# A change to a kernel

A Trainium2 kernel in raw Bass for eight cores. Each change is traced through the code before it is run; then its result is given, and at the end why.

## The inputs

From the reference program:

~~~python
D_MODEL = 1024
BATCH = 4
SEQ = 4096
DEPTH = 1
GRID_W = 64
HEAD_DIM = 64
D_ATTN = D_MODEL // 2
N_Q_HEADS = D_ATTN // HEAD_DIM
N_KV_HEADS = 2
Q_PER_KV = N_Q_HEADS // N_KV_HEADS
D_KV = N_KV_HEADS * HEAD_DIM
Q_BLOCK = 128
ROPE_THETA = 10000.0
AXIS_DIM = HEAD_DIM // 2
N_FREQ = AXIS_DIM // 2
D_LRU = D_MODEL // 2
LRU_BLOCKS = 8
LRU_BLOCK_W = D_LRU // LRU_BLOCKS
LRU_C = 8.0
CONV_W = 4
CONV_PAD = (2, 1)
N_DIR = 2
D_MIX = D_ATTN + D_LRU
D_IN = D_ATTN + 2 * D_KV + 2 * D_LRU
D_FF = 4 * D_MODEL
D_PLE = 256
NORM_EPS = 1e-6
def setup_inputs(seed: int = 0) -> dict:
    key = jax.random.key(seed)
    ks = jax.random.split(key, 24)
    f32 = jnp.float32
    nrm = lambda k, shape, s: jax.random.normal(k, shape, f32) * s
    gain = lambda k, shape: 1.0 + 0.02 * jax.random.normal(k, shape, f32)
    u = jax.random.uniform(ks[12], (DEPTH, N_DIR, D_LRU), f32, 0.9, 0.999)
    a0 = u ** (1.0 / LRU_C)
    lam = jnp.log(a0) - jnp.log1p(-a0)
    return {
        "x": nrm(ks[0], (BATCH, SEQ, D_MODEL), 1.0),
        "p": nrm(ks[1], (DEPTH, BATCH, SEQ, D_PLE), 1.0),
        "mix_norm": gain(ks[2], (DEPTH, D_MODEL)),
        "w_in": nrm(ks[3], (DEPTH, D_MODEL, D_IN), D_MODEL ** -0.5),
        "q_norm": gain(ks[4], (DEPTH, HEAD_DIM)),
        "k_norm": gain(ks[5], (DEPTH, HEAD_DIM)),
        "conv_w": nrm(ks[6], (DEPTH, CONV_W, D_LRU), CONV_W ** -0.5),
        "conv_b": nrm(ks[7], (DEPTH, D_LRU), 0.01),
        "lru_wa": nrm(ks[8], (DEPTH, N_DIR, LRU_BLOCKS, LRU_BLOCK_W, LRU_BLOCK_W), LRU_BLOCK_W ** -0.5),
        "lru_ba": nrm(ks[9], (DEPTH, N_DIR, D_LRU), 0.01),
        "lru_wx": nrm(ks[10], (DEPTH, N_DIR, LRU_BLOCKS, LRU_BLOCK_W, LRU_BLOCK_W), LRU_BLOCK_W ** -0.5),
        "lru_bx": nrm(ks[11], (DEPTH, N_DIR, D_LRU), 0.01),
        "lru_lambda": lam,
        "attn_out_norm": gain(ks[13], (DEPTH, D_ATTN)),
        "lru_out_norm": gain(ks[14], (DEPTH, D_LRU)),
        "w_out": nrm(ks[15], (DEPTH, D_MIX, D_MODEL), D_MIX ** -0.5),
        "mlp_norm": gain(ks[16], (DEPTH, D_MODEL)),
        "w_up": nrm(ks[17], (DEPTH, D_MODEL, D_FF), D_MODEL ** -0.5),
        "w_down": nrm(ks[18], (DEPTH, D_FF, D_MODEL), D_FF ** -0.5),
        "ple_norm": gain(ks[19], (DEPTH, D_MODEL)),
        "w_ple_gate": nrm(ks[20], (DEPTH, D_MODEL, D_MODEL), D_MODEL ** -0.5),
        "w_ple_proj": nrm(ks[21], (DEPTH, D_PLE, D_MODEL), D_PLE ** -0.5),
        "final_norm": gain(ks[22], (D_MODEL,)),
    }
~~~

## The kernel

This version passes the check below. Parts that the changes do not touch are left out, as marked.

~~~python
import numpy as np
import concourse.bass as bass
import concourse.mybir as mybir
from concourse.bass_utils import run_bass_kernel_spmd
F32 = mybir.dt.float32
BF16 = mybir.dt.bfloat16
ALU = mybir.AluOpType
AF = mybir.ActivationFunctionType
AX = mybir.AxisListType
D = 1024
S_FULL = 4096
TOK = 2048
D_IN = 1792
D_FF = 4096
EPS = 1e-6
N_CORES = 8
SCALE = 64 ** -0.5
TABLES = {"ln": "natural_log_exp_and_others", "tanh": "exp_and_others", "gelu": "gelu_and_others", "sqrt": "sqrt_and_others"}
P_MIX, P_MLP, P_PLE, P_CONV, P_CONVB, P_LBA, P_LBX, P_LAM, P_AG, P_LG, P_FG = 0, 8, 16, 24, 44, 48, 56, 64, 72, 76, 80
M_NB, M_TMP, M_THI, M_TLO, M_HBA, M_HBX, M_HCL = 16, 17, 24, 44, 64, 72, 80
class T:
    def __init__(self, nc, name, ncols, dt, at):
        self.ap = nc.alloc_sbuf_tensor_at(name, [128, ncols], dt, offset=at)[:, :]
        self.pstep = self.ap.ap[0][0]
        self.ncols = ncols
    def v(self, off, dims, p0=0, np_=128):
        return bass.AP(self.ap.tensor, self.ap.offset + p0 * self.pstep + off,
                       [[self.pstep, np_]] + [list(d) for d in dims])
    def c(self, lo, hi, p0=0, np_=128):
        return self.v(lo, [[1, hi - lo]], p0, np_)
    def full(self):
        return self.c(0, self.ncols)
    def rev(self, off, n):
        return self.v(off + n - 1, [[-1, n]])
class Place:
    def __init__(self, nc, at, end):
        self.nc, self.at, self.end = nc, at, end
    def take(self, name, ncols, dt):
        t = T(self.nc, name, ncols, dt, self.at)
        self.at += (ncols * (4 if dt == F32 else 2) + 63) // 64 * 64
        assert self.at <= self.end, (name, self.at, self.end)
        return t
class Count:
    def __init__(self, sem):
        self.sem, self.n = sem, 0
    def on(self, inst):
        inst.then_inc(self.sem, 1)
        self.n += 1
        return self.n
NIT = 512
GATES = [(cc_, 1, 3 - j_) if j_ < 4 else (cc_, 0, j_ - 4) for cc_ in range(4) for j_ in range(6)]
CONV_OF = [4 * cc_ + j_ if j_ < 4 else 4 * cc_ + 7 - j_ for cc_ in range(4) for j_ in range(6)]
N_SET = 6
ROOTS = 4
STEPS = [("conv", 0), ("conv", 1)]
for g_ in range(24):
    STEPS += [("gate", g_, 0), ("gate", g_, 1)]
    c_ = {0: 4 * (g_ // 6) + 3 if g_ >= 6 else 2, 1: 3 if g_ < 6 else None, 2: 4 * (g_ // 6) + 4, 3: 4 * (g_ // 6) + 5,
          5: 4 * (g_ // 6) + 6}.get(g_ % 6)
    if c_ is not None and c_ < 16:
        STEPS.append(("conv", c_))
STEP = {s_: k_ for k_, s_ in enumerate(STEPS)}
PAIR_OF = [(4, 0, 2, 6)[k_ % 4] for k_ in range(len(STEPS))]
def tail_units(tb):
    us = [("assq", tb), ("gap", 4.3)]
    us += [("out", tb, d) for d in range(8)]
    us += [("gap", 1.5)]
    us += [("up", tb, j) for j in range(4)] + [("hssq", tb, 0)] + [("up", tb, j) for j in range(4, 32)]
    us += [("down", tb, d, part) for d in range(8) for part in range(4)]
    us += [("gap", 3.0), ("hssq", tb, 1), ("pgate", tb, 0)]
    for d in range(1, 8):
        us += [("pgate", tb, d), ("proj", tb, d - 1)]
    us += [("proj", tb, 7), ("gap", 2.5), ("hssq", tb, 2)]
    return us
COST = {"lssq": 2.0, "assq": 0.86, "out": 1.72, "hssq": 1.72, "up": 1.72, "down": 1.72, "pgate": 1.72, "proj": 0.43}
def added(tb, k):
    return tb < 2 or (tb == 2 and k == 0)
def squares_until(tb, k):
    return sum(1 if added(t_, k) else 8 for t_ in range(tb + 1))
EMPTIES = {"lssq": "a", "assq": "a", "out": "d", "hssq": "a", "up": "a", "down": "d", "pgate": "d", "proj": "d", "qp": "d", "qt": "d"}
# ... lines 81 to 87 stand in the diff
    tot_, sum_ = sum(costs_), 0.0
    for u_, c_ in zip(us_, costs_):
# ... lines 90 to 98 stand in the diff
N_DOWN = sum(1 for u_ in REST if u_[0] == "down")
LAST = (REST[:4] + FOURTH[:1] + REST[4:N_DOWN] + FOURTH[1:5] + REST[N_DOWN:-1] + FOURTH[5:9] + REST[-1:] + FOURTH[9:])
BESIDE = {u_ for s_ in SLOTS for u_ in s_}
UNITS = [u_ for s_ in SLOTS for u_ in s_] + LAST
USE, EMPTIED, BANK, USE_BEFORE = {}, [], [], []
for i_, u_ in enumerate(UNITS):
    if u_[0] in EMPTIES:
        if u_[0] in ("down", "qp") and u_[-1]:
            USE[u_] = USE[u_[:-1] + (0,)]
            continue
        USE[u_] = k_ = len(EMPTIED)
        e_ = EMPTIES[u_[0]]
        EMPTIED.append((e_, 1 + sum(1 for x_, _ in EMPTIED if x_ == e_)))
        if i_ < len(UNITS) - len(LAST):
            BANK.append(6 + k_ % 2)
        else:
            BANK.append((6, 7, 0, 1, 2, 3)[k_ % 6])
        USE_BEFORE.append(max([j_ for j_ in range(k_) if BANK[j_] == BANK[k_]] + [-1]))
ROOT = {u_: i_ + 1 for i_, u_ in enumerate(u_ for u_ in UNITS if u_[0] in ("assq", "hssq"))}
def piece_of(u):
    at = {"out": 0, "up": 2, "down": 10, "pgate": 18}
    if u[0] not in at:
        return None
    return 20 * u[1] + at[u[0]] + (u[2] if u[0] == "down" else u[2] // 4)
PIECES = []
LAST_USE = {}
for u_ in UNITS:
    if piece_of(u_) is not None:
        if piece_of(u_) not in PIECES:
            PIECES.append(piece_of(u_))
        LAST_USE[piece_of(u_)] = USE[u_]
N_RING = 3
RING = {p_: (i_ % N_RING, i_ // N_RING + 1) for i_, p_ in enumerate(PIECES)}
def build_program():
    nc = bass.Bass("TRN2", target_bir_lowering=False)
    def din(name, shape):
        return nc.dram_tensor(name, list(shape), F32, kind="ExternalInput").ap()
    xT_d = din("xT", [D, S_FULL])
    pT_d = din("pT", [256, TOK])
    w_in = din("w_in", [D, D_IN])
    ropeC = din("ropeC", [S_FULL, 64])
    ropeS = din("ropeS", [S_FULL, 64])
    gqk = din("gqk", [1, 256])
    prm_d = din("prm", [128, 96])
    wbd_d = din("wbd", [16 * 128, 128])
    wst_d = din("wst", [20 * 128, 4096])
    w_proj = din("w_proj", [128, 2048])
    out_d = nc.dram_tensor("out", [D, TOK], F32, kind="ExternalOutput").ap()
    wqb_d = nc.dram_tensor("wqb", [128, 4096], BF16).ap()
    xb_d = nc.dram_tensor("xb", [3 * 128, 4096], BF16).ap()
    wbf_d = nc.dram_tensor("wbf", [20 * 128, 4096], BF16).ap()
    w_in_v = w_in.rearrange("(c p) n -> p c n", p=128)
    xT_v = xT_d.rearrange("(c p) n -> p c n", p=128)
    out_v = out_d.rearrange("(c p) n -> p c n", p=128)
    END = 229344
    K = Place(nc, 16512, END)
    identf = K.take("identf", 128, F32)
    identb = K.take("identb", 128, BF16)
    ones = K.take("ones", 128, BF16)
    onef = K.take("onef", 16, F32)
    prm = K.take("prm", 96, F32)
    gq = K.take("gq", 256, F32)
    misc = K.take("misc", 96, F32)
    thb = K.take("thb", 20, BF16)
    colQ = K.take("colQ", 16, F32)
    KT = [K.take(f"KT{i}", 512, BF16) for i in range(8)]
    VX = [K.take(f"VX{i}", 4 * 192, BF16) for i in range(8)]
    QT = [K.take(f"QT{i}", 4 * 512, BF16) for i in range(4)]
    WP = K.take("WP", 2048, BF16)
# ... lines 168 to 193 left out
    qnb = [A.take(f"qn{k}", 640, F32) for k in range(2)]
    t2b = [A.take(f"t2{k}", 640, F32) for k in range(2)]
    qrb = [A.take(f"qr{k}", 640, BF16) for k in range(2)] + [T(nc, "qr2", 640, BF16, dn_at)]
# ... lines 197 to 215 left out
    for i in range(N_SET):
# ... lines 217 to 219 left out
        LA.append(at_.take(f"la{i}", 1024, F32))
        LI.append(at_.take(f"li{i}", 1024, F32))
# ... lines 222 to 224 left out
    HB = C.take("HB", 2048, F32)
# ... lines 226 to 285 left out
    s_fp, s_fa, s_fd = sem("s_fp"), sem("s_fa"), sem("s_fd")
# ... lines 287 to 292 left out
    s_tq, s_sqq, s_ssf, s_srq, s_qnq, s_cpq, s_qrq = (sem("s_tq"), sem("s_sqq"), sem("s_ssf"), sem("s_srq"), sem("s_qnq"),
                                                      sem("s_cpq"), sem("s_qrq"))
# ... lines 295 to 308 left out
    with nc.Block() as block:
        @block.sync
        def _(e):
# ... lines 312 to 362 left out
            e.wait_ge(s_fp, USE["qt", 15] + 1)
            x_load(0)
            for n, w in enumerate(PIECES):
# ... lines 366 to 384 left out
        def _(e):
# ... lines 386 to 413 left out
            def rotate(t):
                blk, i, k = t // 4, t % 4, t % 2
                o, sl = with_q(blk), blk % 2
                sq_, qn, t2, qr = sqb[k], qnb[k], t2b[k], qrb[t % 3]
# ... lines 418 to 422 left out
                if o:
                    e.tensor_tensor(out=t2.v(0, [[256, 2], [32, 8], [1, 32]]), in0=qn.v(256, [[-256, 2], [32, 8], [1, 32]]),
                                    in1=GSq[sl].v(i * 64, [[32, 2], [0, 8], [1, 32]]), op=ALU.mult)
                q.on(e.tensor_tensor(out=t2.v(512, [[64, 2], [32, 2], [1, 32]]), in0=qn.v(576, [[-64, 2], [32, 2], [1, 32]]),
# ... lines 427 to 431 left out
                if o:
                    e.tensor_tensor(out=qr.v(0, [[32, 2], [64, 8], [1, 32]]), in0=sq_.v(0, [[256, 2], [32, 8], [1, 32]]),
                                    in1=t2.v(0, [[256, 2], [32, 8], [1, 32]]), op=ALU.add)
                e.tensor_tensor(out=qr.v(512, [[32, 2], [64, 2], [1, 32]]), in0=sq_.v(512, [[64, 2], [32, 2], [1, 32]]),
# ... lines 436 to 464 left out
            for k, s in enumerate(STEPS):
# ... lines 466 to 471 left out
            def lssq(tb):
                if tb == 0:
                    e.wait_ge(s_yg, 8)
                if tb >= 2:
                    e.wait_ge(s_fp, USE["lssq", tb - 2] + 1)
                for cc in range(4):
                    i_ = square(ylq[tb % 2].c(cc * 512, (cc + 1) * 512), YLF[cc].c(tb * 512, (tb + 1) * 512))
                i_.then_inc(s_ylq, 1)
            def qp(t, part):
                if part:
                    e.wait_ge(s_fd, EMPTIED[USE["qp", t, 0]][1])
                    square(sqf[t % 2].full(), qf[t % 2].full()).then_inc(s_sqq, 1)
            def qn(t):
                blk, i, k = t // 4, t % 4, t % 2
                e.wait_ge(s_tq, blk)
                e.wait_ge(s_qnq, t - 3)
                q.on(e.tensor_tensor(out=t2f[k].v(0, [[256, 2], [32, 8], [1, 32]]), in0=qnf[k].v(256, [[-256, 2], [32, 8], [1, 32]]),
                                     in1=tqS[blk - 1].v(i * 64, [[32, 2], [0, 8], [1, 32]]), op=ALU.mult))
                if t >= 7:
                    e.wait_ge(s_fp, USE["qt", t - 3] + 1)
                e.wait_ge(s_cpq, t - 3)
                e.wait_ge(q.sem, q.n)
                e.tensor_tensor(out=qrf[t % 3].v(0, [[32, 2], [64, 8], [1, 32]]), in0=sqf[k].v(0, [[256, 2], [32, 8], [1, 32]]),
                                in1=t2f[k].v(0, [[256, 2], [32, 8], [1, 32]]), op=ALU.add).then_inc(s_qrq, 1)
            def y_sq(u):
                if u >= 4:
                    e.wait_ge(s_fp, USE["assq", u // 4 - 1] + 1)
                e.wait_ge(s_y0, u + 1)
                square(ysq[u % 4].full(), y0[u % 4].full()).then_inc(s_ysq, 1)
            def h_sq(tb, d, k):
                if added(tb, k):
                    h_ = H[tb % 2].c(d * 512, (d + 1) * 512)
                    if d == 0:
                        q.on(square(sum_h.full(), h_))
                        return
                    q.on(square(sq_n[d % 2].full(), h_))
                    e.wait_ge(q.sem, q.n)
                    if d < 7:
                        q.on(e.tensor_tensor(out=sum_h.full(), in0=sum_h.full(), in1=sq_n[d % 2].full(), op=ALU.add))
                    else:
                        e.tensor_tensor(out=sum_b.full(), in0=sum_h.full(), in1=sq_n[d % 2].full(), op=ALU.add).then_inc(s_hs[k], 1)
                    return
                square(SQ_[tb].c(d * 512, (d + 1) * 512), H[tb % 2].c(d * 512, (d + 1) * 512)).then_inc(s_hs[k], 1)
            def out(tb, d):
                if d == 0:
                    if tb == 0:
                        e.wait_ge(s_yln, 16)
                    elif tb < 3:
                        e.wait_ge(s_fp, USE["hssq", tb - 1, 2] + 1)
                e.wait_ge(s_fd, EMPTIED[USE["out", tb, d]][1])
                h_sq(tb, d, 0)
            def up(tb, j):
                if j == 0:
                    if tb:
                        e.wait_ge(s_fp, USE["proj", tb - 1, 7] + 1)
                    e.dma_start(out=pb.v(0, [[512, 2], [1, 512]]),
                                in_=pT_d.rearrange("(c p) n -> p c n", p=128)[:, :, tb * 512:(tb + 1) * 512]).then_inc(d_pb, 16)
            def down(tb, d, part):
                if part == 3:
                    if d == 0:
                        e.wait_ge(s_fp, USE["hssq", tb, 0] + 1)
                    e.wait_ge(s_h2, 8 * tb + d + 1)
                    h_sq(tb, d, 1)
            def proj(tb, d):
                if d == 0:
                    e.wait_ge(s_fp, USE["hssq", tb, 1] + 1)
                e.wait_ge(s_h3, 8 * tb + d + 1)
                h_sq(tb, d, 2)
            def hssq(tb, k):
                if tb == 3 and k == 2:
                    e.wait_ge(s_r, ROOT["hssq", tb, 2])
# ... lines 543 to 549 stand in the diff
                for u in SLOTS[m] if m < PAIRS else []:
                    if u[0] in todo:
                        todo[u[0]](*u[1:])
            for u in LAST:
                if u[0] in todo:
                    todo[u[0]](*u[1:])
        @block.tensor
        def _(e):
            def mm(out, lhsT, rhs, start, stop):
                return e.matmul(out, lhsT=lhsT, rhs=rhs, start=start, stop=stop)
            def ssq(blk):
                e.wait_ge(s_sqx, blk + 1)
                if blk >= 5:
                    e.wait_ge(s_sqp, blk - 4)
                if blk:
                    e.wait_ge(s_col, blk)
                for c in range(8):
                    i_ = mm(PS(6, 0, [[1, 512]]), ones.full(), sqx.c(c * 512, (c + 1) * 512), c == 0, c == 7)
                i_.then_inc(s_ssq, 1)
            def cols(blk):
                e.wait_ge(s_l, blk + 1)
                for i in range(4):
                    i_ = mm(PS(6, i, [[1, 1]]), lb[blk % 2].c(i * 128, (i + 1) * 128, np_=1), onef.c(0, 1, np_=1), True, True)
                i_.then_inc(s_cpe, 1)
            def qk_transpose(t):
                e.wait_ge(s_qr, t + 1)
                if t >= 1:
                    e.wait_ge(s_qke, t)
                qr = qrb[t % 3]
                if with_q(t // 4):
                    for g in range(4):
                        e.transpose(out=PSB(7, g * 128, [[1, 128]]), in_=qr.c(g * 128, (g + 1) * 128), identity=identb.full())
                e.transpose(out=PSB(7, 512, [[1, 128]]), in_=qr.c(512, 640), identity=identb.full()).then_inc(s_qt, 1)
            def fm_group(blk, j, n):
                if n == 0:
                    e.wait_ge(s_winf, 8)
                if n == 4:
                    e.wait_ge(s_wing, 8)
                if n >= 2:
                    e.wait_ge(s_fme, n - 1)
                for c in range(8):
                    i_ = mm(PS(4 + n % 2, 0, [[1, 512]]), winf.c(c * 1024 + j * 128, c * 1024 + (j + 1) * 128),
                            xT[blk % 3].c(c * 512, (c + 1) * 512), c == 0, c == 7)
                i_.then_inc(s_fm, 1)
            def qkv(t):
                blk, i = t // 4, t % 4
                x_, b0 = xT[blk % 3], (t % 2) * 2
                if t == 0:
                    e.wait_ge(d_x0[0], 16)
                    e.wait_ge(d_x0[1], 16)
                elif i == 0:
                    e.wait_ge(d_xT[blk % 3], 16 * ((blk - 1) // 3 + 1))
                if t >= 2:
                    e.wait_ge(s_vx, t - 1)
                    e.wait_ge(s_qn, t - 1)
                for c in range(8):
                    if t == 0:
                        e.wait_ge(s_winq, c + 1)
                    if with_q(blk):
                        mm(PS(b0, 0, [[1, 512]]), x_.c(c * 512 + i * 128, c * 512 + (i + 1) * 128),
                           winq.c(c * 768, c * 768 + 512), c == 0, c == 7)
                    i_ = mm(PS(b0 + with_q(blk), 0, [[1, 256]]), x_.c(c * 512 + i * 128, c * 512 + (i + 1) * 128),
                            winq.c(c * 768 + 512, c * 768 + 768), c == 0, c == 7)
                i_.then_inc(s_qkv, 1)
            e.wait_ge(s_const, 1)
            ssq(0)
            qkv(0)
            cols(0)
            qkv(1)
            for n in range(4):
# ... lines 620 to 644 left out
            def qk(n):
# ... lines 646 to 648 left out
                if n == 128:
                    e.wait_ge(s_fd, EMPTIED[USE["qt", 15]][1])
# ... lines 651 to 682 left out
            def qp(t, part):
                u, blk, i = ("qp", t, part), t // 4, t % 4
# ... lines 685 to 692 left out
            def qt(t):
                u = ("qt", t)
# ... lines 695 to 700 left out
            def lssq(tb):
                u = ("lssq", tb)
# ... lines 703 to 707 left out
            def assq(tb):
                u = ("assq", tb)
# ... lines 710 to 731 left out
            def hssq(tb, k):
                u = ("hssq", tb, k)
# ... lines 734 to 742 left out
            def up(tb, j):
                u = ("up", tb, j)
# ... lines 745 to 752 left out
            def down(tb, d, part):
                u = ("down", tb, d, part)
# ... lines 755 to 775 left out
            def proj(tb, d):
                u = ("proj", tb, d)
# ... lines 778 to 784 left out
            todo = {"lssq": lssq, "assq": assq, "out": out, "hssq": hssq, "up": up,
                    "down": down, "pgate": pgate, "proj": proj, "qp": qp, "qt": qt}
# ... lines 787 to 804 left out
            for k, s in enumerate(STEPS):
# ... lines 806 to 835 left out
            for m in range(PAIRS):
# ... lines 837 to 841 left out
                for u in SLOTS[m]:
                    if u[0] in todo:
                        todo[u[0]](*u[1:])
                if m % 16 == 0:
                    pv(2 * m)
            for u in LAST:
                todo[u[0]](*u[1:])
        @block.scalar
        def _(e):
# ... lines 851 to 854 left out
            def table(*names):
                if not loaded or loaded[-1] not in names:
                    e.preload_act_table_set(TABLES[names[0]])
                    loaded.append(names[0])
            tmp = misc.c(M_TMP, M_TMP + 8)
            table("ln")
# ... lines 861 to 949 left out
                    logs(blk + 1)
                if t >= 4:
                    part2(t - 2)
                if t >= 24 and t % 2 == 0:
                    diagonals((t - 24) // 2)
            part2(30)
            part2(31)
            def gate(g, ty):
                cc, d, p = GATES[g]
                k, col = g % N_SET, d * 4 + cc
                if g >= N_SET:
                    e.wait_ge(s_scan, g - N_SET + 1)
                e.wait_ge(s_rp, STEP["gate", g, ty] + 1)
                table("tanh")
                act((LA, LI)[ty][k].full(), PB(("gate", g, ty)), AF.Tanh, scale=0.5,
                    bias=misc.c((M_HBA, M_HBX)[ty] + col, (M_HBA, M_HBX)[ty] + col + 1)).then_inc(s_ra, 1)
            def decay(g):
                cc, d, p = GATES[g]
                k, col = g % N_SET, d * 4 + cc
                table("tanh")
                e.wait_ge(s_ra, 2 * g + 1)
                act(LA[k].full(), LA[k].full(), AF.Exp, scale=misc.c(M_HCL + col, M_HCL + col + 1),
                    bias=misc.c(M_HCL + col, M_HCL + col + 1)).then_inc(s_aa, 1)
            def square(g):
                e.wait_ge(s_aa, g + 1)
                if g >= 3:
                    e.wait_ge(s_mul, g - 2)
                q.on(act(LR[g % 3].full(), LA[g % N_SET].full(), AF.Square))
                return q.n
            def root_of(g, n):
                e.wait_ge(q.sem, n)
                act(LR[g % 3].full(), LR[g % 3].full(), AF.Sqrt, scale=-0.25, bias=0.25).then_inc(s_sqt, 1)
            def roots(b):
                table("sqrt")
                g = ROOTS * b
                n = [square(g), square(g + 1)]
                for k in range(ROOTS):
                    root_of(g + k, n[k])
                    if k + 2 < ROOTS:
                        n.append(square(g + k + 2))
            gelu()
            e.wait_ge(s_msc, 1)
            for g in range(24):
                gate(g, 0)
                gate(g, 1)
                if g and g % ROOTS == 0:
                    roots(g // ROOTS - 1)
                decay(g)
            roots(24 // ROOTS - 1)
            def exp(n):
                e.wait_ge(s_qk, n + 1)
                if n == 0:
                    e.wait_ge(s_scan, 20)
                if n >= 4:
                    e.wait_ge(s_pv, n // 2 - 1)
                table("tanh", "ln")
                act(PT[n % 4].full(), PS(2 * (n % 2), 0, [[1, 1024]]), AF.Exp, scale=SCALE,
                    bias=misc.c(M_NB, M_NB + 1)).then_inc(s_exp, 1)
            def sums_out(u):
                e.wait_ge(s_pv, 16 * u + 16)
                if u >= 4:
                    e.wait_ge(s_yan, 4 * (u // 4))
                act(y0[u % 4].full(), PS(4, 0, [[1, 512]]), AF.Copy).then_inc(s_ua, 1)
            def lssq(tb):
                u = ("lssq", tb)
                table("ln")
                e.wait_ge(s_fp, USE[u] + 1)
                if tb >= 2:
                    e.wait_ge(s_yln, 4 * (tb - 1))
# ... lines 1019 to 1025 stand in the diff
                if t >= 6:
                    e.wait_ge(s_qnq, t - 5)
                q.on(act(ssf[k].c(8, 16), ssf[k].c(0, 8), AF.Ln, scale=1.0 / 64, bias=colQ.c(t, t + 1)))
                e.wait_ge(q.sem, q.n)
                act(ssf[k].c(16, 24), ssf[k].c(8, 16), AF.Exp, scale=-0.5).then_inc(s_srq, 1)
            def root(u, ri, scale, power):
                e.wait_ge(s_fp, USE[u] + 1)
                act(rr[ri % 2].full(), FB(u), AF.Ln, scale=scale, bias=EPS).then_inc(s_fa, 1)
                e.wait_ge(s_fa, EMPTIED[USE[u]][1])
                act(rr[ri % 2].full(), rr[ri % 2].full(), AF.Exp, scale=power).then_inc(s_r, 1)
            def assq(tb):
                table("ln")
                if tb == 0:
                    e.wait_ge(s_yln, 16)
                else:
                    e.wait_ge(s_fd, EMPTIED[USE["pgate", min(tb - 1, 1), 7]][1])
                root(("assq", tb), 0, 1.0 / 512, -0.5)
            def hssq(tb, k):
                table("ln")
                if k == 0 and tb:
                    e.wait_ge(s_o, 8 * tb)
                elif k == 1:
                    e.wait_ge(s_yan, 4 * tb + 4 if tb < 2 else 16)
                    if tb == 3:
                        e.wait_ge(s_fd, EMPTIED[USE["pgate", 2, 7]][1])
                elif k == 2:
                    e.wait_ge(s_fd, EMPTIED[USE["down", tb, 7, 3]][1])
                root(("hssq", tb, k), 1 + k, 1.0 / D, (-1.0, -0.5, -0.5)[k])
            def up(tb, j):
                m = 32 * tb + j
                e.wait_ge(s_fp, USE["up", tb, j] + 1)
                if m >= 2:
                    e.wait_ge(s_at, m - 1)
                act(rl[j % 2].full(), FB(("up", tb, j)), AF.Relu).then_inc(s_fa, 1)
            def h_bf(tb, gcol, d):
                act(HB_[tb].c(d * 512, (d + 1) * 512), H[tb % 2].c(d * 512, (d + 1) * 512), AF.Copy,
                    scale=prm.c(gcol + d, gcol + d + 1)).then_inc(s_hb, 1)
            def out_after(tb, d):
                if d == 0 and 0 < tb < 3:
                    e.wait_ge(s_fp, USE["pgate", tb - 1, 7] + 1)
                e.wait_ge(s_fd, EMPTIED[USE["out", tb, d]][1])
                h_bf(tb, P_MLP, d)
            def down_after(tb, d, part):
                if part == 3:
                    e.wait_ge(s_h2, 8 * tb + d + 1)
                    h_bf(tb, P_PLE, d)
            def pgate_after(tb, d):
                e.wait_ge(s_fd, EMPTIED[USE["pgate", tb, d]][1])
                table("tanh")
                act(gz[d % 2].full(), gz[d % 2].full(), AF.Tanh, scale=0.5).then_inc(s_gz, 1)
            def proj_after(tb, d):
# ... lines 1077 to 1083 stand in the diff
                if m < PAIRS:
                    exp(2 * m)
                if m and m % 16 == 0:
                    sums_out(m // 16 - 1)
                if m < PAIRS:
                    exp(2 * m + 1)
                for u in (SLOTS[m - 1] if m else []) + (LAST if m == PAIRS else []):
                    if before and before[0] in after:
                        after[before[0]](*before[1:])
                    if u[0] in todo:
                        todo[u[0]](*u[1:])
                    before = u
        @block.vector
        def _(e):
            q = Count(q_dve)
            def tt(out, in0, in1, op):
                return e.tensor_tensor(out=out, in0=in0, in1=in1, op=op)
            def ts(out, in0, s1, op0):
                return e.tensor_scalar(out=out, in0=in0, scalar1=s1, scalar2=None, op0=op0)
            def stt(out, in0, scalar, in1, op0, op1):
                return e.scalar_tensor_tensor(out=out, in0=in0, scalar=scalar, in1=in1, op0=op0, op1=op1)
            def sync(inst):
                e.wait_ge(q.sem, q.on(inst))
            e.wait_ge(d_prm, 32)
            ts(misc.c(M_HBA, M_HBA + 8), prm.c(P_LBA, P_LBA + 8), 0.5, ALU.mult)
            ts(misc.c(M_HBX, M_HBX + 8), prm.c(P_LBX, P_LBX + 8), 0.5, ALU.mult)
            q.on(e.tensor_copy(out=thb.full(), in_=prm.c(P_CONV, P_CONV + 20)))
            e.wait_ge(s_lam, 1)
            sync(ts(misc.c(M_HCL, M_HCL + 8), misc.c(M_TMP, M_TMP + 8), -4.0, ALU.mult))
            q.on(e.tensor_copy(out=misc.c(M_THI, M_THI + 20), in_=thb.full()))
            e.tensor_reduce(out=misc.c(M_TMP, M_TMP + 1), in_=gq.c(0, 64), axis=AX.X, op=ALU.max, apply_absolute_value=True)
            sync(e.tensor_reduce(out=misc.c(M_TMP + 1, M_TMP + 2), in_=gq.c(128, 192), axis=AX.X, op=ALU.max,
                                 apply_absolute_value=True))
            q.on(tt(misc.c(M_TLO, M_TLO + 20), prm.c(P_CONV, P_CONV + 20), misc.c(M_THI, M_THI + 20), ALU.subtract))
            sync(tt(misc.c(M_NB, M_NB + 1), misc.c(M_TMP, M_TMP + 1), misc.c(M_TMP + 1, M_TMP + 2), ALU.mult))
            ts(misc.c(M_NB, M_NB + 1), misc.c(M_NB, M_NB + 1), -8.0, ALU.mult).then_inc(s_msc, 1)
            def tabs(blk):
                sl = blk % 2
                e.wait_ge(d_tab[sl], 32 * (blk // 2 + 1))
                if blk >= 2:
                    e.wait_ge(s_qr, 4 * (blk - 1))
                tC, tS = tabC[sl].v(0, [[64, 4], [1, 64]]), tabS[sl].v(0, [[64, 4], [1, 64]])
                if with_q(blk):
                    tt(GCq[sl].v(0, [[64, 4], [1, 64]]), tC, gq.v(0, [[0, 4], [1, 64]]), ALU.mult)
                    tt(GSq[sl].v(0, [[64, 4], [1, 64]]), tS, gq.v(64, [[0, 4], [1, 64]]), ALU.mult)
                tt(GCk[sl].v(0, [[64, 4], [1, 64]]), tC, gq.v(128, [[0, 4], [1, 64]]), ALU.mult)
                tt(GSk[sl].v(0, [[64, 4], [1, 64]]), tS, gq.v(192, [[0, 4], [1, 64]]), ALU.mult).then_inc(s_tab, 1)
            def part1(t):
                o, k = with_q(t // 4), t % 2
                sq_, sst = sqb[k], sstb[k]
                e.wait_ge(s_sq, t + 1)
                if o:
                    e.tensor_reduce(out=sst.c(0, 8), in_=sq_.v(0, [[32, 8], [256, 2], [1, 32]]), axis=AX.XY, op=ALU.add)
                e.tensor_reduce(out=sst.c(8, 10), in_=sq_.v(512, [[32, 2], [64, 2], [1, 32]]), axis=AX.XY,
                                op=ALU.add).then_inc(s_ss, 1)
            def part2(t):
                blk, i, k = t // 4, t % 4, t % 2
                o, sl = with_q(blk), blk % 2
                b0 = (t % 2) * 2
                ko = 512 if o else 0
                sq_, qn, sst = sqb[k], qnb[k], sstb[k]
                e.wait_ge(s_srt, t + 1)
                if o:
                    tt(qn.v(0, [[256, 2], [32, 8], [1, 32]]), PS(b0, 0, [[256, 2], [32, 8], [1, 32]]),
                       sst.v(20, [[0, 2], [1, 8], [0, 32]]), ALU.mult)
                tt(qn.v(512, [[64, 2], [32, 2], [1, 32]]), PS(b0, ko, [[64, 2], [32, 2], [1, 32]]),
                   sst.v(28, [[0, 2], [1, 2], [0, 32]]), ALU.mult).then_inc(s_qn, 1)
                e.wait_ge(s_qn, t + 1)
                e.wait_ge(s_tab, blk + 1)
                if o:
                    tt(sq_.v(0, [[256, 2], [32, 8], [1, 32]]), qn.v(0, [[256, 2], [32, 8], [1, 32]]),
                       GCq[sl].v(i * 64, [[32, 2], [0, 8], [1, 32]]), ALU.mult)
                i_ = tt(sq_.v(512, [[64, 2], [32, 2], [1, 32]]), qn.v(512, [[64, 2], [32, 2], [1, 32]]),
# ... lines 1157 to 1160 left out
                t2, qr = t2b[k], qrb[t % 3]
                e.wait_ge(s_qr, max(t - 1, 4))
                n_ = q.on(tt(t2.v(512, [[64, 2], [32, 2], [1, 32]]), qn.v(576, [[-64, 2], [32, 2], [1, 32]]),
# ... lines 1164 to 1166 left out
                tt(qr.v(512, [[32, 2], [64, 2], [1, 32]]), sq_.v(512, [[64, 2], [32, 2], [1, 32]]),
# ... lines 1168 to 1236 left out
            def scan(g):
# ... lines 1238 to 1245 left out
                if d == 0:
                    init = HF[0].c(1023, 1024) if p else 0.0
                    o_, a_, u_ = hf.full(), la.full(), li.full()
                else:
                    init = 0.0 if p == 3 else HB.c(1024, 1025) if p == 0 else HF[(j - 1) % 2].c(0, 1)
                    o_ = hf.rev(0, 1024) if p >= 2 else HB.rev(p * 1024, 1024)
                    a_, u_ = la.rev(0, 1024), li.rev(0, 1024)
                e.tensor_tensor_scan(out=o_, data0=a_, data1=u_, initial=init, op0=ALU.mult,
# ... lines 1254 to 1298 left out
            def qp(t, part):
                if part:
                    if t >= 6:
                        e.wait_ge(s_sqq, t - 5)
                    e.wait_ge(s_fp, USE["qp", t, 0] + 1)
                    e.tensor_copy(out=qf[t % 2].full(), in_=FB(("qp", t, 0))).then_inc(s_fd, 1)
            def qs(t):
                k = t % 2
                if t % 4 == 0:
                    b = t // 4 - 1
                    e.wait_ge(d_tq[b], 32)
                    for t_, o in ((tqC[b], 0), (tqS[b], 64)):
                        i_ = tt(t_.v(0, [[64, 4], [1, 64]]), t_.v(0, [[64, 4], [1, 64]]), gq.v(o, [[0, 4], [1, 64]]), ALU.mult)
                    i_.then_inc(s_tq, 1)
                if t >= 6:
                    e.wait_ge(s_srq, t - 5)
                e.wait_ge(s_sqq, t - 3)
                e.tensor_reduce(out=ssf[k].c(0, 8), in_=sqf[k].v(0, [[32, 8], [256, 2], [1, 32]]), axis=AX.XY,
                                op=ALU.add).then_inc(s_ssf, 1)
            def qn(t):
# ... lines 1319 to 1324 left out
                   ssf[k].v(16, [[0, 2], [1, 8], [0, 32]]), ALU.mult).then_inc(s_qnq, 1)
                e.wait_ge(s_qnq, t - 3)
                tt(sqf[k].v(0, [[256, 2], [32, 8], [1, 32]]), qnf[k].v(0, [[256, 2], [32, 8], [1, 32]]),
                   tqC[blk - 1].v(i * 64, [[32, 2], [0, 8], [1, 32]]), ALU.mult).then_inc(s_cpq, 1)
            def qt(t):
                u, blk, i = ("qt", t), t // 4, t % 4
                e.wait_ge(s_fp, USE[u] + 1)
                e.tensor_copy(out=QT[blk].v(i * 128, [[512, 4], [1, 128]]),
                              in_=PSB(BANK[USE[u]], 0, [[128, 4], [1, 128]])).then_inc(s_fd, 1)
            def lssq(tb):
                e.wait_ge(s_rl, tb + 1)
                e.wait_ge(s_yg, 8)
                for cc in range(4):
                    stt(GX[cc].c(tb * 512, (tb + 1) * 512), YLF[cc].c(tb * 512, (tb + 1) * 512),
                        prm.c(P_LG + cc, P_LG + cc + 1), rlt[tb % 2].full(), ALU.mult, ALU.mult).then_inc(s_yln, 1)
            def assq(tb):
                if tb == 0:
                    e.wait_ge(s_yln, 16)
                e.wait_ge(s_r, ROOT["assq", tb])
                for g in range(4):
                    stt(yan[g].full(), y0[g].full(), prm.c(P_AG + g, P_AG + g + 1), rr[0].full(), ALU.mult,
                        ALU.mult).then_inc(s_yan, 1)
            def h(tb, d):
                return H[tb % 2].c(d * 512, (d + 1) * 512)
            def out(tb, d):
                u = ("out", tb, d)
                e.wait_ge(s_fp, USE[u] + 1)
                e.wait_ge(d_hx[tb % 2], 16 * (tb // 2 + 1))
                tt(h(tb, d), FB(u), h(tb, d), ALU.add).then_inc(s_fd, 1)
            def up_after(tb, j):
                e.wait_ge(s_fa, EMPTIED[USE["up", tb, j]][1])
                tt(AT.c(j * 512, (j + 1) * 512), rl[j % 2].full(), rl[j % 2].full(), ALU.mult).then_inc(s_at, 1)
            def down(tb, d, part):
                if part < 3:
                    return
                u = ("down", tb, d, 3)
                e.wait_ge(s_r, ROOT["hssq", tb, 0])
                if d >= 2:
                    e.wait_ge(s_h2, 8 * tb + d - 1)
                elif tb:
                    e.wait_ge(s_h3, 8 * tb)
                e.wait_ge(s_fp, USE[u] + 1)
                tt(gz[d % 2].full(), FB(u), rr[1].full(), ALU.mult).then_inc(s_fd, 1)
                e.wait_ge(s_fd, EMPTIED[USE[u]][1])
                tt(h(tb, d), h(tb, d), gz[d % 2].full(), ALU.add).then_inc(s_h2, 1)
            def pgate(tb, d):
                u = ("pgate", tb, d)
                e.wait_ge(s_r, ROOT["hssq", tb, 1])
                if d < 2:
                    e.wait_ge(s_h2, 8 * tb + 8)
                else:
                    e.wait_ge(s_h3, 8 * tb + d - 1)
                e.wait_ge(s_fp, USE[u] + 1)
                tt(gz[d % 2].full(), FB(u), rr[0].full(), ALU.mult).then_inc(s_fd, 1)
            def proj(tb, d):
                u = ("proj", tb, d)
                e.wait_ge(s_gz, 8 * tb + d + 1)
                e.wait_ge(s_fp, USE[u] + 1)
                stt(gz[d % 2].full(), gz[d % 2].full(), 1.0, FB(u), ALU.add, ALU.mult).then_inc(s_fd, 1)
                e.wait_ge(s_fd, EMPTIED[USE[u]][1])
                stt(h(tb, d), gz[d % 2].full(), 0.5, h(tb, d), ALU.mult, ALU.add).then_inc(s_h3, 1)
            def hssq(tb, k):
                if k == 2:
                    e.wait_ge(s_r, ROOT["hssq", tb, 2])
                    e.wait_ge(s_h3, 8 * tb + 8)
                    if tb == 3:
                        e.wait_ge(s_fg, 8)
                        for d in range(0, 8, 2):
                            tt(fgh[d].full(), fgh[d].full(), rr[1].full(), ALU.mult).then_inc(s_o, 1)
# ... lines 1394 to 1400 stand in the diff
            for m in range(PAIRS + 2):
                if m and m % 16 == 0:
                    sums_out(m // 16 - 1)
                for u in SLOTS[m] if m < PAIRS else []:
                    if u[0] in todo:
                        todo[u[0]](*u[1:])
                    if before and before[0] in after:
                        after[before[0]](*before[1:])
                    before = u
                if m >= 16 and m % 16 < 2:
                    recip(m // 16 - 1, 2 * (m % 16))
                    recip(m // 16 - 1, 2 * (m % 16) + 1)
            for u in LAST:
                if u[0] in todo:
                    todo[u[0]](*u[1:])
                if before and before[0] in after:
                    after[before[0]](*before[1:])
                before = u
    return nc
def _rope_tables_local(t):
    rows = S_FULL // 64
    pos = np.arange(S_FULL)
    row = (pos // 64).astype(np.float32)
    col = (pos % 64).astype(np.float32)
    inv = (np.float32(10000.0) ** (-np.arange(16, dtype=np.float32) / np.float32(16))).astype(np.float32)
    ang_r = row[:, None] * inv[None, :]
    ang_c = col[:, None] * inv[None, :]
    cs = np.stack([np.cos(ang_r), np.cos(ang_c)], axis=1).astype(np.float32)
    sn = np.stack([np.sin(ang_r), np.sin(ang_c)], axis=1).astype(np.float32)
    C = np.concatenate([cs.reshape(S_FULL, 32), cs.reshape(S_FULL, 32)], axis=1)
    Sg = np.concatenate([-sn.reshape(S_FULL, 32), sn.reshape(S_FULL, 32)], axis=1)
    if t == 0:
        order = np.arange(S_FULL)
    else:
        order = np.concatenate([np.arange(4095, 2047, -1), np.arange(2047, -1, -1)])
    return np.ascontiguousarray(C[order]), np.ascontiguousarray(Sg[order])
def _perm_sai(v64):
    v = np.asarray(v64).reshape(2, 2, 16)
    perm = v.transpose(1, 0, 2).reshape(64)
    swap = v[:, ::-1, :].transpose(1, 0, 2).reshape(64)
    return perm, swap
def prep_inputs(inp):
    f = lambda a: np.ascontiguousarray(np.asarray(a, dtype=np.float32))
    x = f(inp["x"])
    p = f(inp["p"])[0]
    w_in = f(inp["w_in"])[0]
    qcols = np.zeros(512, np.int64)
    for s in range(2):
        for hp in range(8):
            head = (hp % 2) * 4 + hp // 2
            for a in range(2):
                for i in range(16):
                    qcols[s * 256 + hp * 32 + a * 16 + i] = head * 64 + a * 32 + s * 16 + i
    kcols = np.zeros(128, np.int64)
    for s in range(2):
        for h in range(2):
            for a in range(2):
                for i in range(16):
                    kcols[s * 64 + h * 32 + a * 16 + i] = 512 + h * 64 + a * 32 + s * 16 + i
    cols = np.concatenate([qcols, kcols, np.arange(640, D_IN)])
    w_in_p = np.ascontiguousarray(w_in[:, cols])
    gqp, gqs = _perm_sai(f(inp["q_norm"])[0])
    gkp, gks = _perm_sai(f(inp["k_norm"])[0])
    gqk = np.concatenate([gqp, gqs, gkp, gks])[None, :].astype(np.float32)
    def pc(v, n):
        return np.asarray(v, np.float32).reshape(n, 128).T
    conv_w = f(inp["conv_w"])[0]
    attn_g = f(inp["attn_out_norm"])[0].reshape(8, 64)
    ag = np.zeros((128, 4), np.float32)
# ... lines 1470 to 1488 left out
    for t in range(2):
# ... lines 1490 to 1513 left out
        for e in range(2):
            for ty, wsrc in enumerate((wa, wx)):
# ... lines 1516 to 1521 left out
    for c in range(N_CORES):
# ... lines 1523 to 1531 left out
        in_maps.append(m)
# ... lines 1533 to 1549 left out
~~~

## The check

Each version is built for the chip and then run in the instruction-level simulator with its race detector on. The run must end, and the outputs must be finite and agree with the reference within bounds. A version can fail by a data race, a semaphore race, a deadlock, NaN or inf, wrong values, a read of memory that it has not written, or a refusal by the build. The simulator fills memory that was never written with NaN and refuses most reads of bytes that still belong to an earlier tile.

## Change 1, to the kernel above

~~~diff
--- before.py
+++ after.py
@@ -81,7 +81,7 @@
 PAIRS = NIT // 2
 THIRD = tail_units(2)
 CUT = THIRD.index(("down", 2, 6, 0))
-WINDOWS = [([("lssq", tb_) for tb_ in range(4)], 20, 52), (tail_units(0), 67, 131), (tail_units(1), 131, 195), (THIRD[:CUT], 195, 256)]
+WINDOWS = [(tail_units(0), 67, 131), (tail_units(1), 131, 195), (THIRD[:CUT], 195, 256)]
 SLOTS = [[] for _ in range(PAIRS)]
 for us_, lo_, hi_ in WINDOWS:
     costs_ = [u_[1] if u_[0] == "gap" else 0.22 if u_[0] == "hssq" and added(*u_[1:]) else COST[u_[0]] for u_ in us_]
@@ -90,9 +90,13 @@
         if u_[0] != "gap":
             SLOTS[min(hi_ - 1, lo_ + int((hi_ - lo_) * sum_ / tot_))].append(u_)
         sum_ += c_
+for tb_, p_ in enumerate((9, 11, 16, 18)):
+    SLOTS[(0, 0, 10, 12)[tb_]].append(("lsq", tb_))
+    SLOTS[p_].append(("lssq", tb_))
+    SLOTS[p_ + 3].append(("ln", tb_))
 for t_ in range(4, 16):
-    p_ = 9 + round(3.6 * (t_ - 4))
-    for u_, o_ in ((("qp", t_, 0), 0), (("qp", t_, 1), 1), (("qs", t_), 2), (("qn", t_), 4), (("qt", t_), 7)):
+    p_ = 12 + round(3.6 * (t_ - 4))
+    for u_, o_ in ((("qp", t_, 0), 0), (("qp", t_, 1), 1), (("qs", t_), 2), (("qr", t_), 3), (("qn", t_), 5), (("qt", t_), 8)):
         SLOTS[p_ + o_].append(u_)
 REST = [u_ for u_ in THIRD[CUT:] if u_[0] != "gap"]
 FOURTH = [u_ for u_ in tail_units(3) if u_[0] != "gap"]
@@ -543,7 +547,7 @@
                     e.wait_ge(s_fg, 8)
                     for d in range(1, 8, 2):
                         e.tensor_tensor(out=fgh[d].full(), in0=fgh[d].full(), in1=rr[1].full(), op=ALU.mult).then_inc(s_op, 1)
-            todo = {"lssq": lssq, "out": out, "up": up, "down": down, "proj": proj, "hssq": hssq, "qp": qp, "qn": qn}
+            todo = {"lsq": lssq, "out": out, "up": up, "down": down, "proj": proj, "hssq": hssq, "qp": qp, "qn": qn}
             for m in range(PAIRS + 3):
                 if m >= 18 and (m - 18) % 16 == 0:
                     y_sq((m - 18) // 16)
@@ -1019,7 +1023,7 @@
                 act(rlt[tb % 2].full(), FB(u), AF.Ln, scale=1.0 / 512, bias=EPS).then_inc(s_fa, 1)
                 e.wait_ge(s_fa, EMPTIED[USE[u]][1])
                 act(rlt[tb % 2].full(), rlt[tb % 2].full(), AF.Exp, scale=-0.5).then_inc(s_rl, 1)
-            def qs(t):
+            def qr(t):
                 k = t % 2
                 table("ln")
                 e.wait_ge(s_ssf, t - 3)
@@ -1077,7 +1081,7 @@
                 if tb == 3:
                     e.wait_ge(s_h3, 8 * tb + d + 1)
                     act(fgh[d].full(), H[1].c(d * 512, (d + 1) * 512), AF.Copy, scale=prm.c(P_FG + d, P_FG + d + 1)).then_inc(s_fg, 1)
-            todo = {"lssq": lssq, "assq": assq, "hssq": hssq, "up": up, "qs": qs}
+            todo = {"lssq": lssq, "assq": assq, "hssq": hssq, "up": up, "qr": qr}
             after = {"out": out_after, "down": down_after, "pgate": pgate_after, "proj": proj_after}
             before = None
             for m in range(PAIRS + 1):
@@ -1394,7 +1398,7 @@
                         return
                     for d in range(8):
                         stt(h(tb, d), h(tb, d), prm.c(P_FG + d, P_FG + d + 1), rr[1].full(), ALU.mult, ALU.mult).then_inc(s_o, 1)
-            todo = {"lssq": lssq, "assq": assq, "out": out,
+            todo = {"ln": lssq, "assq": assq, "out": out,
                     "down": down, "pgate": pgate, "proj": proj, "hssq": hssq, "qp": qp, "qs": qs, "qn": qn, "qt": qt}
             after = {"up": up_after}
             before = None
~~~

### Trace

1. Hunks.
 - WINDOWS: the lssq window over slots 20 to 52 goes.
 - Slot lists: `("lsq", tb_)` goes in slots 0, 0, 10, 12; `("lssq", tb_)` in 9, 11, 16, 18; `("ln", tb_)` in 12, 14, 19, 21. The q chain starts at 12 instead of 9, gains `("qr", t_)` at +3, moves qn from +4 to +5 and qt from +7 to +8. This alters `USE`, `EMPTIED`, `BANK` and so the values of waits on s_fp, s_fd, s_fa.
 - Pool `todo`: key lsq for its square pass (ylq, s_ylq).
 - Scalar: `def qs` becomes `def qr` (ssf, s_srq), twice.
 - Vector `todo`: key ln for its lssq (GX, rlt, s_yln).

2. Names. "lsq", "ln" and "qr" are not in `EMPTIES`, so they get no `USE`. The tensor loop guards with `if u[0] in todo` inside SLOTS, and LAST holds none of them. `COST` is looked up only for tail units. Each new key has one reader: lsq on Pool, ln on Vector, qr on Scalar; qs stays on Vector only. Nothing is lost.

3. Slot numbers. `p_ = 12 + round(3.6 * (t_ - 4))` for t = 4..15 gives 12, 16, 19, 23, 26, 30, 34, 37, 41, 44, 48, 52. qp part 1 lies at 13, 17, 20, 24, 27, 31, 35, 38, 42, 45, 49, 53. qt lies at 20, 24, 27, 31, 34, 38, 42, 45, 49, 52, 56, 60. The last, 60, is before the tail's slot 67.

4. USE for the first trips, walking UNITS: lssq0 (slot 9) 0, lssq1 (11) 1, qp4 (12) 2, lssq2 (16) 3, qp5 (16) 4, lssq3 (18) 5, qp6 (19) 6, qt4 (20) 7, qp7 (23) 8, qt5 (24) 9. Banks alternate 6, 7: qp6 in bank 6, qt4 in bank 7. A qp's two parts thus never share a bank with the use between them.

5. Can the lssq chain lock up? Pool lsq(2) at slot 10 waits `USE["lssq", tb - 2] + 1` = 1, met at tensor slot 9; lsq(3) at 12 waits 2, met at slot 11. Vector ln(0) at slot 12 waits s_rl 1, from Scalar's slot 9, which Scalar runs in iteration 10. Scalar lssq2 (slot 16) waits `s_yln` 4, from ln(0). lssq3 (slot 18) waits 8, from ln(1) at slot 14, which waits s_rl 2 from slot 11. Every wait points to an earlier slot. The `s_yg` wait of lsq(0) moves to Pool's slot 0; its producers are in lines left out, but Pool has no slot work other than lsq(0) and lsq(1) before slot 10.

6. ylq and rlt. lsq(0) and lsq(1) fill ylq[0] and ylq[1]; the two later ones wait as in step 5. ln reads rlt[tb % 2], and Scalar's `s_yln` wait guards its reuse. No overlap there.

7. ssf and sqf with the new spacing. Vector qs6 (slot 21) waits s_srq 1; Scalar qr6 (22) waits s_qnq 1. Pool's square for t=6 (slot 20) follows Pool qn4 (slot 17), which reads sqf[0], through a chain of waits: qn4's `s_qrq`, tensor's and Vector's qt4, and Pool's own wait on s_fd. qrf: Pool qn7 (slot 28) waits for qt4 through `USE["qt", t - 3] + 1`. These hold.

8. Counters against real order. `EMPTIED` numbers uses by first appearance, and qp takes its number at part 0: `USE[u_] = USE[u_[:-1] + (0,)]`. For class "d" that gives qp4 1, qp5 2, qp6 3, qt4 4. The actual increments come from Vector's qp, which acts only under `if part:`, and from qt. Question: does any qt come between a qp's part 0 and part 1?
 Slot 20 holds qt4 and qp(6,1). The append loop runs t = 4 before t = 6, so SLOTS[20] is qt4, then qp(6,1). Part 0 of qp6 is in slot 19. So numbering has qp6 before qt4, while execution has qt4 before qp6.
 With the old starts 9, 13, 16, 20, 23, 27, 31, 34, 38, 41, 45, 49, part 1 lay at 10, 14, 17, 21, 24, 28, 32, 35, 39, 42, 46, 50 and qt at 16, 20, 23, 27, 30, 34, 38, 41, 45, 48, 52, 56: no common slot. The passing code kept both orders equal; the new +8 breaks that.

9. Following slot 20. Tensor issues qt4 and then qp(6,1). The line that increments s_fp for qp is left out; Vector's reading after `USE["qp", t, 0] + 1` only in part 1 fits an increment at part 1. Vector qt4 waits s_fp ≥ 8, which with that reading means both groups are done, so its PSUM read is late but right. It then copies into QT with `.then_inc(s_fd, 1)`: s_fd goes from 2 to 3. Next Vector does `e.tensor_copy(out=qf[t % 2].full(), ...)` for t=6 into qf[0], raising s_fd to 4.
 Pool's qp(6,1): `e.wait_ge(s_fd, EMPTIED[USE["qp", t, 0]][1])` is `wait_ge(s_fd, 3)`. It is met by qt4's copy. Then `square(sqf[t % 2].full(), qf[t % 2].full())` reads qf[0] while, or before, Vector writes t=6 there.
 Does another wait order them? Vector's copy waits `s_sqq` t-5 = 1, the square of t=4, not this one. Pool's qn4 at slot 17 and y_sq(0) at 18 wait for earlier Vector work only. Nothing orders the write of qf[0] with the read. The Trainium skill's overview says that engines run in parallel and order only through semaphores, so Vector's program order does not protect Pool.

10. Repetition and neighbours. qt5 with qp(7,1) at 24, qt6 with qp(8,1) at 27, qt7 with qp(9,1) at 31, and again at 38, 42, 45, 49 show the same inversion. On the PSUM side, qp7 (bank 6) comes after qp6, and if tensor's omitted wait uses the same `EMPTIED` value 3, it passes before Vector has emptied bank 6; that wait is not printed.

11. Kind of failure. All s_fd increments come from Vector in order, so the third is always qt4's: the wait has one definite increment, only the wrong one. That is not a semaphore race. No engine is stopped for ever in slot 20: tensor issues qp(6,1) right behind qt4, so s_fp can reach 8. Stale squares would also give wrong norms, but only after the unordered access.

12. Weighing. The lssq move, renames and buffer reuse hold as traced. The certain fault is the inverted order of qt4 and qp(6,1): Pool's square of qf[0] is released one increment early and is unordered with Vector's copy. The race detector is expected to report a data race on qf at t=6; wrong values come second.

Verdict before the run: it fails with a data race (chance of passing: 4 in 100).

### Result

The version failed with a data race.

~~~text
RaceCondition: Single-core race (core 0)
READ(qf0_202) without proper synchronization with prior op WRITE(qf0_202) which is DVE instruction #404, but this READ is only synchronized with DVE instructions through #403.
Prior Instruction I-21680 : DVE TensorCopy out=[dt.float32@qf0_202_set:[[512, 128], [1, 512]]] in=[dt.float32@ps_set+3072:[[4096, 128], [1, 512]]]  update:S[s_fd]++1
Current Instruction I-777 :  PL TensorTensor out=[dt.float32@sqf0_204_set:[[512, 128], [1, 512]]] in=[dt.float32@qf0_202_set:[[512, 128], [1, 512]], dt.float32@qf0_202_set:[[512, 128], [1, 512]]] op=AluOpType.mult  update:S[s_sqq]++1
~~~

## Trying a fix

Steps 8 and 9 found this: Pool I-777 is the `qf[0]` square, and DVE #404 the unordered copy before it; #403 fits qt4's copy, the third s_fd count. Qt must avoid every qp part 1 slot. Offset 7 does; 9 collides at 35 and 53, and 10 delays qt15 to 62.

~~~diff
--- before.py
+++ after.py
@@ -97,5 +97,5 @@
 for t_ in range(4, 16):
     p_ = 12 + round(3.6 * (t_ - 4))
-    for u_, o_ in ((("qp", t_, 0), 0), (("qp", t_, 1), 1), (("qs", t_), 2), (("qr", t_), 3), (("qn", t_), 5), (("qt", t_), 8)):
+    for u_, o_ in ((("qp", t_, 0), 0), (("qp", t_, 1), 1), (("qs", t_), 2), (("qr", t_), 3), (("qn", t_), 5), (("qt", t_), 7)):
         SLOTS[p_ + o_].append(u_)
 REST = [u_ for u_ in THIRD[CUT:] if u_[0] != "gap"]
~~~

Qt now lies at 19, 23, 26, 30, 33, 37, 41, 44, 48, 51, 55, 59, never in a part 1 slot, and precedes any part 0 it shares a slot with. Counts and execution therefore agree again. Qt4 and qp6 swap banks, and qt follows qn by two slots instead of three; all waits still point backwards. Left-out waits and a later fault hidden by this one remain the risk. Chance of passing: 86 in 100.

The patched version passed the check.

The pass confirms that with qt at offset 7 this race is gone, and the checks found no second fault; the patched version was not run on a chip. The patch cures the fault and adds no wait. It gives up one slot between qn and qt, not the other moves. "All waits still point backwards" is too wide: Pool's qn waits for Vector's qn of the same slot, and left-out waits were guessed at.

## Why change 1 failed

The rule, from the code, is that a count names its producer only if numbering follows execution order. `EMPTIED` numbers a qp at part 0, but Vector raises s_fd for it in part 1. Before the change, qt's slots kept clear of part 1. The Trainium skill's overview says that engines are unsynchronized, so a chip could square stale data too.

The trace in hindsight. Steps 8 and 9 decided it. Recounting the slots, uses and banks agrees, and the shared slots are eight: 20, 24, 27, 31, 38, 42, 45, 49.

Step 9's reading that s_fp rises at part 1 rests on left-out tensor lines; the race does not need it. Step 5's s_yg producers are also unprinted, and its "Every wait points to an earlier slot" is too wide: Scalar's lssq waits for `USE[u] + 1` on s_fp, a count of the tensor engine's lssq in the same slot. Step 10's second hazard, qp7 entering bank 6 too early, depends on an unprinted wait and was not seen as a failure. In the patched version the two orders are equal, so the inversion behind it is gone there.

To carry over. When slot offsets in a generated schedule move, and a counter is numbered at one part of a unit but raised at a later part, list which other units of the same counter fall between the two parts, and compare numbering order with execution order.
